# A change to a kernel

A Trainium2 kernel in raw Bass. Each change is traced through the code before it is run; then its result is given, and at the end why.

## The inputs

From the reference program:

~~~python
D_MODEL = 2048
BATCH = 1
SEQ = 256
DEPTH = 1
DEC_BATCH = 8
DEC_SEQ = 8
PAST_LEN = 2048
PAGE_SIZE = 128
NORM_EPS = 1e-6
RWKV_HEAD_DIM = 64
RWKV_WIDTH = D_MODEL // 2
RWKV_HEADS = RWKV_WIDTH // RWKV_HEAD_DIM
W_LORA = 96
A_LORA = 96
G_LORA = 256
RWKV_PROJ = 3 * RWKV_WIDTH + W_LORA + A_LORA + G_LORA
RWKV_GN_EPS = 64e-5
V_DIM = 128
MLA_WIDTH = D_MODEL - RWKV_WIDTH
MLA_HEADS = MLA_WIDTH // V_DIM
Q_LORA = 512
KV_LORA = 256
NOPE_DIM = 128
ROPE_DIM = 64
ROPE_THETA = 10000.0
MLA_SCALE = (NOPE_DIM + ROPE_DIM) ** -0.5
Q_BLOCK = 128
IN_PROJ = RWKV_PROJ + Q_LORA + KV_LORA + ROPE_DIM
MIX_WIDTH = RWKV_WIDTH + MLA_WIDTH
MEM_TOKENS = 256
MEM_HEADS = 4
MEM_HEAD_DIM = 128
MEM_WIDTH = MEM_HEADS * MEM_HEAD_DIM
MEM_SCALE = MEM_HEAD_DIM ** -0.5
N_GROUPS = 4
EXPERTS_PER_GROUP = 8
N_EXPERTS = N_GROUPS * EXPERTS_PER_GROUP
TOP_K = 2
EXPERT_FF = 512
MOE_BLOCK = 128
kernel_name = "hymba_rwkv7_mla_hmoe_step"
F32 = jnp.float32
~~~

The reference program's inputs, by name, type and shape:

~~~text
x_prompt: float32 [1, 256, 2048]
x_sample: float32 [8, 8, 2048]
mem_prompt: float32 [1, 256, 2048]
cache_kv_latent: float32 [1, 160, 128, 256]
cache_k_rope: float32 [1, 160, 128, 64]
cache_mem_k: float32 [1, 8, 256, 4, 128]
cache_mem_v: float32 [1, 8, 256, 4, 128]
state_rwkv: float32 [1, 8, 16, 64, 64]
state_rwkv_shift: float32 [1, 8, 3520]
page_table: int32 [8, 16]
ln_mix_g: float32 [1, 2048]
w_in: float32 [1, 2048, 4352]
rwkv_mu: float32 [1, 3520]
rwkv_w0: float32 [1, 1024]
rwkv_w_w2: float32 [1, 96, 1024]
rwkv_a0: float32 [1, 1024]
rwkv_w_a2: float32 [1, 96, 1024]
rwkv_w_g2: float32 [1, 256, 1024]
rwkv_k_k: float32 [1, 1024]
rwkv_k_a: float32 [1, 1024]
rwkv_r_k: float32 [1, 16, 64]
rwkv_gn_g: float32 [1, 1024]
rwkv_gn_b: float32 [1, 1024]
mla_q_norm_g: float32 [1, 512]
mla_w_qb: float32 [1, 512, 1536]
mla_kv_norm_g: float32 [1, 256]
mla_w_kvb: float32 [1, 256, 2048]
w_out: float32 [1, 2048, 2048]
ln_mem_g: float32 [1, 2048]
mem_norm_g: float32 [1, 2048]
w_mq: float32 [1, 2048, 512]
w_mk: float32 [1, 2048, 512]
w_mv: float32 [1, 2048, 512]
w_mo: float32 [1, 512, 2048]
ln_moe_g: float32 [1, 2048]
w_router_c: float32 [1, 2048, 4]
b_router_c: float32 [1, 4]
w_router_f: float32 [1, 2048, 32]
b_router_f: float32 [1, 32]
w_gate: float32 [1, 32, 2048, 512]
w_up: float32 [1, 32, 2048, 512]
w_down: float32 [1, 32, 512, 2048]
final_norm_g: float32 [2048]
~~~

## The kernel

This version passes the check below. Parts that the changes do not touch are left out, as marked.

~~~python
import math
from contextlib import ExitStack
import concourse.bass as bass
import numpy as np
from concourse import mybir
F32 = mybir.dt.float32
I32 = mybir.dt.int32
ALU = mybir.AluOpType
ACT = mybir.ActivationFunctionType
AX = mybir.AxisListType
D = 2048
DT = D // 128
SEQ, NB, ND = 256, 8, 8
TILE = (128, 128, NB * ND)
T = sum(TILE)
EPS = 1e-6
RW = 1024
RPROJ = 3 * RW + 96 + 96 + 256
QL, KVL, ROPE = 512, 256, 64
IN_PROJ = RPROJ + QL + KVL + ROPE
MH, NOPE, VD = 8, 128, 128
PAGE, NPG, NPHYS = 128, 16, 160
MLA_SCALE = (NOPE + ROPE) ** -0.5
MEM, MEMH = 256, 4
# ... lines 25 to 30 left out
SLOTS_MAX = T
# ... lines 32 to 94 left out
class Shared:
# ... lines 96 to 110 left out
    def table(self, name):
        at, n = TABLE_AT[name]
        return self.tables_sb[:, at:at + n]
def load_front(nc, d, S):
    with ExitStack() as ctx:
        sb = lambda n, s, t=F32: ctx.enter_context(nc.sbuf_tensor(n, s, t))
        ps = lambda n, s=(128, 512): ctx.enter_context(nc.psum_tensor(n, list(s), F32))
        sem = lambda n: S.semaphore(nc, n)
        rows = sb("vector_rows", [128, 2, 128]); x = sb("x_tokens", [128, 3, D]); prev = sb("prev_rows", [8, RPROJ])
        ss = sb("x_ss", [128, 3]); root = sb("x_root", [128, 3]); inv = sb("x_inv", [128, 3])
        p_r = [ps(f"p_r{i}") for i in range(4)]; p_s = [ps(f"p_s{i}") for i in range(3)]; p_v = ps("p_v")
# ... lines 122 to 267 left out
def project_in(nc, d, S, outs):
    total = len(IN_TILES)
    MIXED = [s for s, (t, _, _) in enumerate(IN_TILES) if t < 28]
    with ExitStack() as ctx:
        sem = lambda n: S.semaphore(nc, "in_" + n)
        sb = lambda n, s, t=F32: ctx.enter_context(nc.sbuf_tensor(n, s, t))
        ps = lambda n: ctx.enter_context(nc.psum_tensor(n, [128, 512], F32))
# ... lines 275 to 303 left out
        with nc.Block() as block:
# ... lines 305 to 319 left out
            def _(pe):
# ... lines 321 to 341 left out
                def sums(j):
                    pe.wait_ge(sq_made, j + 1)
                    pe.wait_ge(nrm_made, j + 1)
                    if j:
                        pe.wait_ge(rooted, j)
                        pe.wait_ge(bonus_made, j)
                    else:
                        pe.wait_ge(z_used, 16)
                    pe.matmul(p_z[0][:, 0:T], S.table("headsum"), sq, start=True, stop=True)
                    pe.matmul(p_z[1][:, 0:T], S.table("headsum"), nrm, start=True, stop=True).then_inc(summed, 1)
# ... lines 352 to 464 left out
                def step(ins):
                    done_[0] += 1
                    ins.then_inc(chain, 1)
                    dve.wait_ge(chain, done_[0])
# ... lines 469 to 534 left out
    both = lambda m, q, e: [((m, q, h), e) for h in range(2)]
# ... lines 536 to 571 left out
def rwkv_heads(nc, d, S, outs, sb):
    with ExitStack() as ctx:
        sem = lambda n: S.semaphore(nc, n)
        ident = S.ident
# ... lines 576 to 578 left out
        S.arena = sb("rw_arena", [128, sum(w for _, w in names)])
        S.at_X, S.at_solve = at["X"], at["solve"]
# ... lines 581 to 597 left out
        rows = {n: x[:, 0:2048].rearrange("p (m n) -> p m n", n=128) for n, x in tok.items()}
# ... lines 599 to 607 left out
        S.nn = flat("X", 0, 4096).rearrange("p (c j n) -> p c j n", c=NCH, j=HP)
        assert at["epos"] == at["cum"] + FULL and HP * 336 >= 2560 and at["tmp"] == at["bb"] + FULL and FULL + 1536 == 4096
        S.y = y = S.al
# ... lines 611 to 616 left out
        bank = [ctx.enter_context(nc.psum_tensor(f"hb{i}", [128, 512], F32)) for i in range(8)]
# ... lines 618 to 643 left out
        with nc.Block() as block:
# ... lines 645 to 710 left out
            def _(pe):
# ... lines 712 to 908 left out
                def chain(c):
# ... lines 910 to 984 left out
            def _(act):
# ... lines 986 to 1057 left out
                for c in range(HP + 1):
# ... lines 1059 to 1075 left out
                    if c < FIN_ROUND:
                        for j in (2 * c, 2 * c + 1):
                            act.activation(k[:, j, :], k[:, j, :], ACT.Identity, bias=S.vec('gn_b')[:, j:j + 1]).then_inc(biased, 1)
# ... lines 1079 to 1081 left out
            def _(dve):
# ... lines 1083 to 1090 left out
                dve.tensor_reduce(DSc[:, :, 0:HP].rearrange("p s j -> p j s"), DSm, AX.X, ALU.add).then_inc(DS_summed, 1)
# ... lines 1092 to 1136 left out
                dve.tensor_tensor(TNS.rearrange("p j (b t) -> p j b t", b=4), Ts[:, :, 0:HP].rearrange("p c j -> p j c").unsqueeze(2).to_broadcast([128, HP, 4, 8]),
                                  S.table("own4").unsqueeze(1).unsqueeze(3).to_broadcast([128, HP, 4, 8]), ALU.mult).then_inc(tns_made, 1)
# ... lines 1139 to 1182 left out
                    done(dve.tensor_tensor(o, o, B(("ch", c))[:, :], ALU.add))
# ... lines 1184 to 1234 left out
def mla_project(nc, d, S, outs):
    with ExitStack() as ctx:
        sb = lambda n, s, t=F32: ctx.enter_context(nc.sbuf_tensor(n, s, t))
        ps = lambda n, s=(128, 512): ctx.enter_context(nc.psum_tensor(n, list(s), F32))
        sem = lambda n: S.semaphore(nc, n)
        w_qb = S.w_qb
        w_ukT = sb("w_ukT", [128, MH, KVL]); w_rope = sb("w_rope", [128, MH // 2, 4, 2 * ROPE]); paired = sem("rope_weights_paired")
        q_nope = sb("q_nope", [128, MH, T]); q_raw = sb("q_raw", [128, MH // 2, T])
        turned_q = sb("turned_q", [128, 2, T]); plain_q = sb("plain_q", [128, 2, T]); turned_k = sb("turned_k", [64, T]); sin_k = sb("sin_k", [64, T])
        sums = sb("feature_sums", [128, 2, T]); root = sb("feature_root", [128, 2, T]); inv = sb("feature_inv", [128, 2, T]); cos_q = sb("cos_q", [128, T]); sin_q = sb("sin_q", [128, T])
        squares = S.q_lat[:, 0, 0:6, :]
        bank = [ps(f"p_proj{i}") for i in range(4)]; p_rot = [ps("p_rot0"), ps("p_rot1")]; p_tok = [ps("p_tok0"), ps("p_tok1")]
# ... lines 1247 to 1261 left out
        with nc.Block() as block:
# ... lines 1263 to 1278 left out
            def _(pool):
# ... lines 1280 to 1285 left out
                pool.tensor_scalar(numbers_f[:, :], numbers_f[:, :], 8.0, S.table("sub_row"), ALU.mult, ALU.add).then_inc(row_steps, 1)
# ... lines 1287 to 1290 left out
            def _(pe):
# ... lines 1292 to 1294 left out
                def rotate(j):
# ... lines 1296 to 1298 left out
                    pe.matmul(p_rot[(j + 1) % 2][:, 0:T], S.table("rot"), q_raw[:, j, :], start=True, stop=True).then_inc(rotated, 1)
                pe.matmul(p_rot[0][0:64, 0:T], S.table("rot")[0:64, 0:64], S.kr[:, :], start=True, stop=True).then_inc(rotated, 1)
                for x in range(2):
                    pe.wait_ge(sums_made, x + 1)
                    pe.matmul(p_tok[x][:, 0:T], S.table("ones"), sums[:, x, :], start=True, stop=True).then_inc(summed, 1)
                pe.wait_ge(gained, 4)
                pe.wait_ge(qb_in[0], 16)
                for j in range(MH // 2):
# ... lines 1307 to 1322 left out
                    if j == UK_AT:
                        pe.wait_ge(kvb_in, 16)
                        for g in range(4):
                            k = at["uk", g]
                            free(k)
                            for hh in range(2):
                                for ci in range(2):
                                    ins = pe.transpose(bank[k % 4][:, 256 * hh + 128 * ci:256 * hh + 128 * ci + 128], S.w_kvb[:, ci, 256 * (2 * g + hh):256 * (2 * g + hh) + 128], S.ident)
                            ins.then_inc(produced, 1)
                    if j == TOK_AT:
# ... lines 1333 to 1335 left out
                        for i, n in enumerate(TILE):
                            if i >= 2:
                                pe.wait_ge(tok_copied, 2 * (i - 1))
                            for ci in range(2):
                                pe.transpose(p_tok[i % 2][0:n, 128 * ci:128 * ci + 128], S.c[:, ci, 128 * i:128 * i + n], S.ident)
                            pe.transpose(p_tok[i % 2][0:n, 256:320], S.kp[:, 128 * i:128 * i + n], S.ident[0:64, 0:64]).then_inc(tok_turned, 1)
                pe.wait_ge(copied[0], nth[at["nope", MH - 1]])
                pe.wait_ge(copied[1], nth[at["uk", 3]])
                for h in range(MH):
                    for ci in range(2):
                        k = at["lat", 2 * h + ci]
                        free(k)
                        pe.matmul(bank[k % 4][:, 0:T], w_ukT[:, h, 128 * ci:128 * ci + 128], q_nope[:, h, :], start=True, stop=True).then_inc(produced, 1)
                    if h == 0:
                        rotate(MH // 2 - 1)
# ... lines 1351 to 1357 left out
            def _(dve):
                dve.tensor_tensor(squares[:, 0:4, :], S.qa[:, :, :], S.qa[:, :, :], ALU.mult).then_inc(squared, 1)
                dve.wait_ge(squared, 1)
                dve.tensor_reduce(sums[:, 0, :], squares[:, 0:4, :].rearrange("p t n -> p n t"), AX.X, ALU.add).then_inc(sums_made, 1)
                dve.tensor_tensor(squares[:, 4:6, :], S.kv[:, :, :], S.kv[:, :, :], ALU.mult).then_inc(squared, 1)
                dve.wait_ge(squared, 2)
                dve.tensor_tensor(sums[:, 1, :], squares[:, 4, :], squares[:, 5, :], ALU.add).then_inc(sums_made, 1)
# ... lines 1365 to 1371 left out
                def rope(j):
# ... lines 1373 to 1377 left out
                    for x in range(2):
                        half = slice(64 * x, 64 * x + 64)
                        ins = dve.tensor_tensor(S.q_pe[:, 2 * j + x, :], plain_q[half, j % 2, :], turned_q[half, j % 2, :], ALU.add)
                    ins.then_inc(turned_by, 1)
                def keep_lat(h):
                    k = at["lat", 2 * h]
                    dve.wait_ge(produced, k + 1)
                    dve.tensor_copy(S.q_lat[:, 0, h, :], bank[k % 4][:, 0:T]).then_inc(copied[0], 1)
                def key_rope():
# ... lines 1387 to 1392 left out
                    dve.tensor_tensor(S.kp[:, :], sin_k[:, :], turned_k[:, :], ALU.add).then_inc(key_steps, 1)
# ... lines 1394 to 1397 left out
                def latent(ci):
                    dve.wait_ge(inverted, 2)
                    dve.scalar_tensor_tensor(S.c[:, ci, :], S.kv[:, ci, :], gains_kv[:, ci:ci + 1], inv[:, 1, :], ALU.mult, ALU.mult).then_inc(latents, 1)
                for j in range(MH // 2):
# ... lines 1402 to 1415 left out
                rope(MH // 2 - 1)
                for h in range(1, MH):
                    keep_lat(h)
            @block.scalar
            def _(act):
                for t in range(4):
                    act.activation(S.qn[:, t, :], S.qa[:, t, :], ACT.Copy, scale=gains_q[:, t:t + 1]).then_inc(gained, 1)
                for x, width in enumerate((QL, KVL)):
                    act.wait_ge(summed, x + 1)
                    act.activation(root[:, x, :], p_tok[x][:, 0:T], ACT.Sqrt, bias=S.eps[:, :], scale=1.0 / width).then_inc(rooted, 1)
                for j in range(MH // 2):
# ... lines 1427 to 1431 left out
                    if j == TOK_AT:
                        for i, n in enumerate(TILE):
                            act.wait_ge(tok_turned, i + 1)
                            act.copy(S.c_tok[0:n, i, :], p_tok[i % 2][0:n, 0:256]).then_inc(tok_copied, 1)
                            act.copy(S.kp_tok[0:n, i, :], p_tok[i % 2][0:n, 256:320]).then_inc(tok_copied, 1)
                for h in range(MH):
                    k = at["lat", 2 * h + 1]
                    act.wait_ge(produced, k + 1)
                    act.copy(S.q_lat[:, 1, h, :], bank[k % 4][:, 0:T]).then_inc(copied[1], 1)
def mla_prompt(nc, d, S):
    with ExitStack() as ctx:
        sb = lambda n, s, t=F32: ctx.enter_context(nc.sbuf_tensor(n, s, t))
        ps = lambda n, s=(128, 1024): ctx.enter_context(nc.psum_tensor(n, list(s), F32))
        sem = lambda n: S.semaphore(nc, n)
        score = sb("score_p", [128, 2, 4, SEQ]); prob = sb("prob_p", [128, 2, 4, SEQ]); probT = sb("probT_p", [128, 4, 2, 128])
        stat = sb("stat_p", [128, 4, 4, 4])
        p_s = [ps("pp_s0"), ps("pp_s1")]; p_t = ps("pp_t"); p_o = ps("pp_o")
        scored = sem("p_scored"); masked = sem("p_masked"); chain = sem("p_chain"); bias = sem("p_bias"); exped = sem("p_exped"); norm = sem("p_norm")
        turned = sem("p_turned"); tv = sem("p_turn_v"); ta = sem("p_turn_a"); made = sem("p_made"); ov = sem("p_out_v")
        GROUPS = [(i, q) for i in range(2) for q in range(2)]
        q_own = sb("q_of_samples", [128, 2, NB * 64]); qp_own = sb("qp_of_samples", [64, NB * 64]); q_apart = sem("q_of_samples_made"); q_spread = sem("q_spread")
        with nc.Block() as block:
            @block.sync
            def _(sp):
                sp.wait_ge(q_apart, 2)
                for a in range(4):
                    rows = slice(32 * a, 32 * a + 32)
                    for c in range(4):
                        sp.dma_start(S.q_pairs[c][rows, :], q_own[32 * c:32 * c + 32, :, :].rearrange("p c n -> p (c n)")).then_inc(q_spread, 16)
                sp.wait_ge(q_apart, 3)
                for a in range(4):
                    rows = slice(32 * a, 32 * a + 32)
                    for c in range(2):
                        sp.dma_start(S.q_parts[8 + c][rows, :], qp_own[32 * c:32 * c + 32, :]).then_inc(q_spread, 16)
                sp.wait_ge(q_spread, 16 * 24)
            @block.gpsimd
            def _(pool):
# ... lines 1469 to 1476 stand in the diff
                    i, q = GROUPS[g]
                    w = 128 * (i + 1)
                    if g >= 2:
                        pe.wait_ge(masked, g - 1)
                    for x in range(4):
                        h = 4 * q + x
                        o = p_s[g % 2][:, 256 * x:256 * x + w]
                        for ci in range(2):
                            pe.matmul(o, S.q_lat[:, ci, h, 128 * i:128 * i + 128], S.c[:, ci, 0:w], start=(ci == 0), stop=False)
                        ins = pe.matmul(o, S.q_pe[:, h, 128 * i:128 * i + 128], S.kp[:, 0:w], start=False, stop=True)
                    ins.then_inc(scored, 1)
                scores(0)
                for g, (i, q) in enumerate(GROUPS):
                    if g + 1 < 4:
                        scores(g + 1)
                    pe.wait_ge(norm, g + 1)
                    if g >= 1:
                        pe.wait_ge(tv, g)
                        pe.wait_ge(ta, g)
                    for x in range(4):
                        for b in range(i + 1):
                            ins = pe.transpose(p_t[:, 256 * x + 128 * b:256 * x + 128 * b + 128], prob[:, g % 2, x, 128 * b:128 * b + 128], S.ident)
# ... lines 1499 to 1503 left out
                    for x in range(4):
                        for ci in range(2):
                            for b in range(i + 1):
                                ins = pe.matmul(p_o[:, 512 * ci + 128 * x:512 * ci + 128 * x + 128], S.c_tok[:, b, 128 * ci:128 * ci + 128], probT[:, x, b, :], start=(b == 0), stop=(b == i))
                    ins.then_inc(made, 1)
            @block.vector
            def _(dve):
                done = [0]
                def step(ins):
                    done[0] += 1
                    ins.then_inc(chain, 1)
                    dve.wait_ge(chain, done[0])
                def largest(g):
                    i, w = GROUPS[g][0], 128 * (GROUPS[g][0] + 1)
                    dve.wait_ge(scored, g + 1)
                    src = p_s[g % 2][:, :].rearrange("p (x n) -> p x n", x=4)
                    if i == 1:
                        step(dve.tensor_copy(score[:, g % 2, :, 0:128], src[:, :, 0:128]))
                    dve.tensor_tensor(score[:, g % 2, :, w - 128:w], src[:, :, w - 128:w], S.table("causal").unsqueeze(1).to_broadcast([128, 4, 128]), ALU.add).then_inc(masked, 1)
                    dve.wait_ge(masked, g + 1)
                    step(dve.tensor_reduce(stat[:, 0, g, :], score[:, g % 2, :, 0:w], AX.X, ALU.max))
                    dve.tensor_scalar(stat[:, 1, g, :], stat[:, 0, g, :], -MLA_SCALE, None, ALU.mult).then_inc(bias, 1)
                def normalize(g):
                    w = 128 * (GROUPS[g][0] + 1)
                    dve.wait_ge(exped, 4 * (g + 1))
                    step(dve.reciprocal(stat[:, 3, g, :], stat[:, 2, g, :]))
                    dve.tensor_tensor(prob[:, g % 2, :, 0:w], prob[:, g % 2, :, 0:w], stat[:, 3, g, :].unsqueeze(2).to_broadcast([128, 4, w]), ALU.mult).then_inc(norm, 1)
                def keep_turned(g):
                    i = GROUPS[g][0]
                    dve.wait_ge(turned, g + 1)
                    if g >= 1:
                        dve.wait_ge(made, g)
                    dve.tensor_copy(probT[:, 0:2, 0:i + 1, :], p_t[:, 0:512].rearrange("p (x b n) -> p x b n", x=2, b=2)[:, :, 0:i + 1, :]).then_inc(tv, 1)
                def keep_out(g):
                    i, q = GROUPS[g]
                    dve.wait_ge(made, g + 1)
                    dve.tensor_copy(S.o_lat[:, :, 4 * q:4 * q + 4, 128 * i:128 * i + 128], p_o[:, :].rearrange("p (c x n) -> p c x n", c=2, x=4)).then_inc(ov, 1)
                largest(0)
                normalize(0)
                for g in range(4):
                    if g < 3:
                        largest(g + 1)
                    keep_turned(g)
                    if g < 3:
                        normalize(g + 1)
                    keep_out(g)
            @block.scalar
            def _(act):
                def exponentials(g):
                    w = 128 * (GROUPS[g][0] + 1)
                    act.wait_ge(bias, g + 1)
                    if g >= 2:
                        act.wait_ge(turned, g - 1)
                    for x in range(4):
                        act.activation(prob[:, g % 2, x, 0:w], score[:, g % 2, x, 0:w], ACT.Exp, bias=stat[:, 1, g, x:x + 1], scale=MLA_SCALE,
                                       accum_out=stat[:, 2, g, x:x + 1]).then_inc(exped, 1)
                exponentials(0)
                for g, (i, q) in enumerate(GROUPS):
                    act.wait_ge(turned, g + 1)
                    if g >= 1:
                        act.wait_ge(made, g)
                    act.copy(probT[:, 2:4, 0:i + 1, :], p_t[:, 512:1024].rearrange("p (x b n) -> p x b n", x=2, b=2)[:, :, 0:i + 1, :]).then_inc(ta, 1)
                    if g < 3:
                        exponentials(g + 1)
NBUF = 3
# ... lines 1569 to 1576 stand in the diff
NCB = (KVL + ROPE) // 32
def mla_sample(nc, d, S):
    with ExitStack() as ctx:
        sb = lambda n, s, t=F32: ctx.enter_context(nc.sbuf_tensor(n, s, t))
        ps = lambda n, s=(128, 512): ctx.enter_context(nc.psum_tensor(n, list(s), F32))
        sem = lambda n: S.semaphore(nc, n)
        lat, rope = S.lat, S.rope
        kT = sb("k_blocks", [128, NCB, NPG * 32])
        prob = sb("prob_s", [128, 8, 4, 32]); probT = S.probT_s
# ... lines 1586 to 1593 stand in the diff
            def _(sp):
                sp.wait_ge(scored, NB)
# ... lines 1596 to 1604 stand in the diff
                    for c in parts:
                        pe.wait_ge(key_turned, NCB * b + c + 1)
                        if c == 0 and b:
                            pe.wait_ge(exped, b)
                        for half in range(2):
                            for a in range(4):
                                quad = slice(32 * a, 32 * a + 32)
# ... lines 1612 to 1659 stand in the diff
            def _(dve):
                done = [0]
                def step(ins):
                    done[0] += 1
                    ins.then_inc(chain, 1)
                    dve.wait_ge(chain, done[0])
                def turn_keys(b, parts):
                    for c in parts:
                        if c == 0:
                            dve.wait_ge(S.lat_in[b % NBUF], 16 * (b // NBUF + 1))
                        if c == 8:
                            dve.wait_ge(S.rope_in[b % NBUF], 16 * (b // NBUF + 1))
                        if b:
                            dve.wait_ge(key_used, NCB * (b - 1) + c + 1)
                        src = lat[b % NBUF][:, :, 32 * c:32 * c + 32] if c < 8 else rope[b % NBUF][:, :, 32 * (c - 8):32 * (c - 8) + 32]
                        dve.transpose(kT[:, c, :].rearrange("p (k n) -> p k n", n=32), src).then_inc(key_turned, 1)
# ... lines 1676 to 1685 stand in the diff
                    dve.tensor_scalar(st(4), st(3), -MLA_SCALE, None, ALU.mult)
                    dve.tensor_scalar(st(4, 1), st(3), -MLA_SCALE, None, ALU.mult).then_inc(bias, 1)
                def sums(b):
                    st = lambda k, half=0: stat[64 * half:64 * half + 64, b % 2, k:k + 1]
                    dve.wait_ge(exped, b + 1)
                    step(dve.tensor_copy(st(7), st(5, 1)))
                    step(dve.scalar_tensor_tensor(st(8), st(5), st(7), st(6), ALU.add, ALU.add))
                    step(dve.reciprocal(st(9), st(8)))
# ... lines 1694 to 1707 stand in the diff
                store(NB - 2)
                store(NB - 1)
            @block.scalar
            def _(act):
                def queries(b):
                    if b:
                        act.wait_ge(scored, b)
                    act.copy(qs[:, :, :, :].rearrange("p c h t -> p (c h) t"), S.q_lat[:, :, :, SEQ + ND * b:SEQ + ND * b + ND].rearrange("p c h t -> p (c h) t"))
                    act.copy(qps[:, :, :], S.q_pe[:, :, SEQ + ND * b:SEQ + ND * b + ND]).then_inc(q_ready, 1)
# ... lines 1717 to 1731 stand in the diff
                    act.activation(o_rows[:, :], p_o[:, 0:KVL], ACT.Copy, scale=stat[:, b % 2, 9:10]).then_inc(rows, 1)
                queries(0)
                for b in range(NB):
                    if b >= 2:
                        scale_rows(b - 2)
                    if b:
                        copies(b - 1)
                    exponentials(b)
                    if b + 1 < NB:
                        queries(b + 1)
                scale_rows(NB - 2)
                copies(NB - 1)
                scale_rows(NB - 1)
def memory_weights(d, c):
    if c < 8:
        return d[('w_mk', 'w_mv')[c // 4]][0].rearrange("(t p) n -> p t n", p=128)[:, 4 * (c % 4):4 * (c % 4) + 4, :]
    return d['w_mq'][0].rearrange("(t p) n -> p t n", p=128)[:, :, 128 * (c - 8):128 * (c - 8) + 128]
def weight_view(raw, c):
    return raw.rearrange("p (t n) -> p t n", t=4 if c < 8 else DT)
def heads_out(nc, d, S):
    w = d['w_out'][0].rearrange("(t p) n -> p t n", p=128)
    with ExitStack() as ctx:
        sem = lambda n: S.semaphore(nc, "ho_" + n)
        sb = lambda n, s, t=F32: ctx.enter_context(nc.sbuf_tensor("ho_" + n, s, t))
        ps = lambda n: ctx.enter_context(nc.psum_tensor("ho_" + n, [128, 512], F32))
# ... lines 1757 to 1759 left out
        p_uv = [ps(f"uv{i}") for i in range(4)]; acc = [ps(f"acc{i}") for i in range(4)]
        uv_made = sem("uv_made"); x_high = sem("x_high"); x_low = sem("x_low"); w_high = sem("w_high"); w_low = sem("w_low"); done = sem("done"); added = sem("added")
        xT_in = sem("xT_in")
        with nc.Block() as block:
            @block.sync
            def _(sp):
# ... lines 1766 to 1769 left out
                sp.wait_ge(uv_made, MH)
# ... lines 1771 to 1781 left out
            def _(pe):
                for h in range(MH):
                    if h >= 4:
                        pe.wait_ge(x_low, 8 + h - 3)
                    for ci in range(2):
                        ins = pe.matmul(p_uv[h % 4][:, 0:T], S.w_kvb[:, ci, 256 * h + 128:256 * h + 256], S.o_lat[:, ci, h, :], start=(ci == 0), stop=(ci == 1))
# ... lines 1788 to 1806 left out
            def _(act):
# ... lines 1808 to 1815 left out
                for h in range(MH):
# ... lines 1817 to 1821 left out
            def _(dve):
# ... lines 1823 to 1830 left out
                for h in range(MH):
# ... lines 1832 to 1840 left out
def memory_in(nc, d, S, outs):
    PARTS = 12
    with ExitStack() as ctx:
        sb = lambda n, s, t=F32: ctx.enter_context(nc.sbuf_tensor(n, s, t))
        sem = lambda n: S.semaphore(nc, "mi_" + n)
# ... lines 1846 to 1853 left out
        bank = [ctx.enter_context(nc.psum_tensor(f"mi_bank{i}", [128, 512], F32)) for i in range(8)]
# ... lines 1855 to 1857 left out
        mem_squared = sem("mem_squared"); mem_summed = sem("mem_summed"); mem_rooted = sem("mem_rooted"); mem_inverted = sem("mem_inverted"); kv_kept = sem("kv_kept"); k_turned = sem("k_turned"); kT_kept = sem("kT_kept"); out = sem("out")
        x_high = sem("x_high"); x_low = sem("x_low"); x_squared = sem("x_squared"); x_added = sem("x_added"); x_summed = sem("x_summed"); x_rooted = sem("x_rooted"); x_inverted = sem("x_inverted"); q_kept = sem("q_kept")
        with nc.Block() as block:
# ... lines 1861 to 1876 left out
            def _(pe):
                pe.wait_ge(S.mem_in, 16)
                for k in range(8):
                    if k >= 4:
                        pe.wait_ge(mem_low, 2 * (k - 4) + 2)
                    for t in range(2):
                        for i in range(2):
                            ins = pe.transpose(p_t[k % 4][:, 256 * t + 128 * i:256 * t + 128 * i + 128], S.mem_tokens[:, i, 128 * (2 * k + t):128 * (2 * k + t) + 128], S.ident)
                    ins.then_inc(turned, 1)
                for c in range(8):
# ... lines 1887 to 1900 left out
                    if c == 6:
                        pe.wait_ge(kv_kept, 2)
                        for h in range(MEMH):
                            for i in range(2):
                                ins = pe.transpose(p_kt[h // 2][:, 256 * (h % 2) + 128 * i:256 * (h % 2) + 128 * i + 128], mem_k[:, i, 128 * h:128 * h + 128], S.ident)
                            if h % 2:
                                ins.then_inc(k_turned, 1)
                pe.wait_ge(x_added, 8)
                pe.matmul(p_sum[:, 0:T], S.table("ones"), total[:, 0:T], start=True, stop=True).then_inc(x_summed, 1)
# ... lines 1910 to 1928 left out
            def _(act):
# ... lines 1930 to 1944 left out
                def token_root():
                    act.wait_ge(mem_summed, 1)
                    act.activation(mem_root[:, :], mem_sum[:, :], ACT.Sqrt, bias=S.eps[:, :], scale=1.0 / D).then_inc(mem_rooted, 1)
# ... lines 1948 to 1964 left out
                for c in range(2, PARTS):
# ... lines 1966 to 1971 left out
                    if c == 9:
                        act.wait_ge(x_summed, 1)
                        act.activation(x_root, p_sum[:, 0:T], ACT.Sqrt, bias=S.eps[:, :], scale=1.0 / D).then_inc(x_rooted, 1)
            @block.vector
            def _(dve):
# ... lines 1977 to 2009 left out
                dve.tensor_reduce(mem_sum[:, :], mem_ss[:, :, :], AX.X, ALU.add).then_inc(mem_summed, 1)
                for c in range(2, PARTS):
# ... lines 2012 to 2024 left out
                    if c == 9:
                        for n in range(2):
                            dve.wait_ge(k_turned, n + 1)
# ... lines 2028 to 2035 left out
def memory_attend(nc, d, S):
    with ExitStack() as ctx:
        sb = lambda n, s, t=F32: ctx.enter_context(nc.sbuf_tensor(n, s, t))
        ps = lambda n, s=(128, 1024): ctx.enter_context(nc.psum_tensor(n, list(s), F32))
        sem = lambda n: S.semaphore(nc, n)
# ... lines 2041 to 2045 left out
        o_rows = S.mix[:, :, :].rearrange("p t n -> p (t n)")[:, MEMH * D // 2:MEMH * D // 2 + NB * 128].rearrange("p (b n) -> p b n", b=NB)
        p_a = [ps("pm_a0"), ps("pm_a1")]; p_b = [ps("pm_b0"), ps("pm_b1")]
        S.wmo_in = [sem(f"wmo_in{i}") for i in range(4)]
        k_in = [sem(f"msk_in{b}") for b in range(NB)]; v_in = sem("msv_in"); q_ready = sem("ms_q")
        scored = sem("mp_scored"); chain = sem("mp_chain"); bias = sem("mp_bias"); exped = sem("mp_exped"); norm = sem("mp_norm"); turned = sem("mp_turned"); kept = sem("mp_kept"); made = sem("mp_made"); out = sem("mp_out")
        k_turned = sem("msk_turned"); k_copied = [sem("msk_copied_v"), sem("msk_copied_a")]
        s_scored = sem("ms_scored"); shifted = sem("ms_shifted"); s_exped = sem("ms_exped"); s_turned = sem("ms_turned"); s_kept = [sem("ms_kept_v"), sem("ms_kept_a")]
        s_made = sem("ms_made"); rows = sem("ms_rows"); o_turned = sem("ms_o_turned")
        with nc.Block() as block:
# ... lines 2055 to 2063 left out
            def _(pool):
                pool.memset(q[:, :, :, :], 0.0).then_inc(q_ready, 1)
                pool.wait_ge(q_ready, 1)
                pool.tensor_copy(q[:, :, :, 0:ND].rearrange("p b h t -> p h b t"), S.mem_q[:, :, SEQ:T].rearrange("p h (b t) -> p h b t", b=NB)).then_inc(q_ready, 1)
            @block.tensor
            def _(pe):
                def sample_scores(x):
# ... lines 2071 to 2073 left out
                    ins.then_inc(s_scored, 1)
# ... lines 2075 to 2080 left out
                def prompt_out(i):
# ... lines 2082 to 2085 left out
                    ins.then_inc(made, 1)
# ... lines 2087 to 2092 left out
                for i in range(2):
                    for h in range(MEMH):
                        ins = pe.matmul(p_a[i][:, 256 * h:256 * h + 256], S.mem_q[:, h, 128 * i:128 * i + 128], S.mem_kT[:, h, :], start=True, stop=True)
                    ins.then_inc(scored, 1)
                for b in range(NB):
# ... lines 2098 to 2103 left out
                    ins.then_inc(k_turned, 1)
                pe.wait_ge(q_ready, 2)
                pe.wait_ge(exped, 2 * MEMH)
# ... lines 2107 to 2127 left out
                pe.wait_ge(rows, 1)
                for b in range(NB):
                    ins = pe.transpose(p_a[1][:, 128 * b:128 * b + 128], o_rows[:, b, :], S.ident)
                ins.then_inc(o_turned, 1)
            def copy_keys(eng, copy, b):
                eng.wait_ge(k_turned, b + 1)
                copy(kT[:, b, :, :].rearrange("p h n -> p (h n)"), p_b[b % 2][:, :]).then_inc(k_copied[b % 2], 1)
            @block.vector
            def _(dve):
                done = [0]
                def step(ins):
                    done[0] += 1
                    ins.then_inc(chain, 1)
                    dve.wait_ge(chain, done[0])
                def normalize(i):
                    dve.wait_ge(exped, MEMH * (i + 1))
                    step(dve.reciprocal(stat[:, 3, i, :], stat[:, 2, i, :]))
                    dve.tensor_tensor(prob[:, i, :, :], prob[:, i, :, :], stat[:, 3, i, :].unsqueeze(2).to_broadcast([128, MEMH, MEM]), ALU.mult).then_inc(norm, 1)
                def keep_out(i):
                    dve.wait_ge(made, i + 1)
                    dve.tensor_copy(S.mem_o[:, :, 128 * i:128 * i + 128], p_b[1][:, 512 * i:512 * i + 512].rearrange("p (h n) -> p h n", h=MEMH)).then_inc(out, 1)
                for i in range(2):
                    dve.wait_ge(scored, i + 1)
                    step(dve.tensor_reduce(stat[:, 0, i, :], p_a[i][:, :].rearrange("p (h n) -> p h n", h=MEMH), AX.X, ALU.max))
                    dve.tensor_scalar(stat[:, 1, i, :], stat[:, 0, i, :], -MEM_SCALE, None, ALU.mult).then_inc(bias, 1)
# ... lines 2153 to 2158 left out
                for x in range(2):
                    scores = p_a[x][:, :].rearrange("p (b n) -> p b n", b=4)
                    dve.wait_ge(s_scored, x + 1)
# ... lines 2162 to 2171 left out
                dve.tensor_tensor(o_rows[:, :, :], p_a[0][:, :].rearrange("p (b n) -> p b n", b=NB), stat_s[:, 2, :].unsqueeze(2).to_broadcast([128, NB, 128]), ALU.mult).then_inc(rows, 1)
                dve.wait_ge(o_turned, 1)
# ... lines 2174 to 2205 left out
    before = sum(n for _, _, n in S.still_parts[g][:k])
# ... lines 2207 to 2213 left out
def memory_out_and_route(nc, d, S):
    T = S.T
    with ExitStack() as ctx:
        sb = lambda n, s, t=F32: ctx.enter_context(nc.sbuf_tensor(n, s, t))
        ps = lambda n, s=(128, 512): ctx.enter_context(nc.psum_tensor(n, list(s), F32))
        sem = lambda n: S.semaphore(nc, n)
        w_out = [out_weights(S), sb("w_mo", [128, MEMH, D // 2])]
        w_router, bias, xT, ident = S.w_router, S.router_bias, S.xT, S.ident
# ... lines 2222 to 2226 left out
        stat = sb("stat", [128, 12, 3])
# ... lines 2228 to 2235 left out
        before = S.tables_sb[:, TABLE_W - 128:TABLE_W]
# ... lines 2237 to 2245 left out
        chain = sem("route_chain"); positions = sem("positions"); counted = sem("counted"); rows_made = sem("rows_made"); h3_late = sem("h3_late"); sel_ready = sem("sel_ready"); parked = sem("parked")
# ... lines 2247 to 2282 left out
                def step(ins):
                    done[0] += 1
                    ins.then_inc(consts, 1)
                    pool.wait_ge(consts, done[0])
# ... lines 2287 to 2402 left out
                def step(ins):
                    done[0] += 1
                    ins.then_inc(chain, 1)
                    dve.wait_ge(chain, done[0])
# ... lines 2407 to 2475 left out
def experts(nc, d, S, outs, ident):
    with ExitStack() as ctx:
        sb = lambda n, s, t=F32: ctx.enter_context(nc.sbuf_tensor(n, s, t))
        ps = lambda n, s=(128, 512): ctx.enter_context(nc.psum_tensor(n, list(s), F32))
        sem = lambda n: S.semaphore(nc, n)
# ... lines 2481 to 2501 left out
        largest = lambda eng: eng.value_load(S.most[0:1, 0:1], min_val=1, max_val=SLOTS_MAX)
# ... lines 2503 to 2508 left out
        with nc.Block() as block:
# ... lines 2510 to 2789 left out
            def _(pool):
                last_row = pool.to_reg(2 * T - 1)
# ... lines 2792 to 2812 left out
def build(nc, d, outs):
    with ExitStack() as ctx:
        sb = lambda n, s, t=F32: ctx.enter_context(nc.sbuf_tensor(n, s, t))
        sem = lambda n: ctx.enter_context(nc.semaphore(n))
        S = Shared()
        S.T = T
        S.x2_dram = nc.dram_tensor("x2_dram", [T, D], F32).ap()
        S.xT_dram = nc.dram_tensor("xT_dram", [128, DT * T], F32).ap()
        S.tables_sb = sb("tables_sb", [128, TABLE_W]); S.vectors = sb("vectors", [128, 256]); S.eps = sb("eps", [128, 1])
        S.ident = S.table("ident")
        S.slot_of = sb("slot_of", [128, 2 * SL]); S.no_row = sb("no_row", [128, 1]); S.row_base = sb("row_base", [128, 1]); S.row_of = sb("row_of", [128, 3, NE, 4])
        S.pos_of = sb("pos_of", [128, 3, NE + 1]); S.most = sb("most", [128, 1], I32); S.shift = sb("shift", [128, 1])
        S.shifted = sem("shifted"); S.w_in = [sem(f"w_in_e{g}") for g in range(6)]
# ... lines 2826 to 2833 left out
        S.qa, S.kv, S.kr, S.k, S.sg, S.st_out = part(128, 4, T), part(128, 2, T), part(64, T), part(128, 8, T), part(128, 2, T), part(128, 512)
        at[0] = 0
        S.mem_kT, S.mem_v, S.mem_q = part(128, MEMH, MEM), part(128, 2, 512), part(128, MEMH, T)
        S.mem_o = S.tables_sb[:, TABLE_AT["centre"][0]:TABLE_AT["centre"][0] + MEMH * T].rearrange("p (h n) -> p h n", h=MEMH)
        S.o_lat = low[:, 0:2 * MH * T].rearrange("p (c h n) -> p c h n", c=2, h=MH)
        S.probT_s = low[:, 2 * MH * T:2 * MH * T + 1024].rearrange("p (j n) -> p j n", j=8)
        S.h3 = low[:, :].rearrange("p (i t q) -> p i t q", i=3, t=DT)
        with ExitStack() as c1:
# ... lines 2842 to 2844 left out
            with ExitStack() as c2:
# ... lines 2846 to 2848 left out
                with ExitStack() as c3:
                    sb3 = lambda n, s, t=F32: c3.enter_context(nc.sbuf_tensor(n, s, t))
                    S.xh, S.xl = sb3("x_high", [128, DT, T], FR), sb3("x_low", [128, DT, T], FR); S.raw = [sb3(f"w_in_raw{i}", [128, DT, 128]) for i in range(RAWS)]
                    S.prev = sb3("mix_prev", [128, 28, NB]); S.raw_in = [S.semaphore(nc, f"raw_in{i}") for i in range(RAWS)]
# ... lines 2853 to 2917 left out
~~~

## The check

Each version is built for the chip and then run in the instruction-level simulator with its race detector on. The run must end, and the outputs must be finite and agree with the reference within bounds. A version can fail by a data race, a semaphore race, a deadlock, NaN or inf, wrong values, a read of memory that it has not written, or a refusal by the build. The simulator fills memory that was never written with NaN and refuses most reads of bytes that still belong to an earlier tile. The race detector takes semaphore waits and drains, with what follows from them, as order. Queue order serves between TensorE's matmuls and transposes, except in the row-tile case below; on another engine it does not order a compute instruction's write after an earlier compute instruction's read, whatever the distance. It also counts as data races, when nothing orders them, two engines on one PSUM bank and 32-partition quadrant, reads included; two matmuls from different row tiles of one tiling mode into one bank and quadrant; and two Pool instructions in which different Q7 cores both read or both write the same 16 partitions, the cores being counted from each operand's start partition. A wait on an engine's compute instruction covers its earlier compute instructions. Most reads of SBUF or PSUM bytes last written under another tensor's name are refused, padding included.

## Change 1, to the kernel above

~~~diff
--- before.py
+++ after.py
@@ -1469,8 +1469,9 @@
                 for ci in range(2):
                     pool.tensor_copy(q_own[:, ci, :].rearrange("p (b h t) -> p h b t", b=NB, h=MH), S.q_lat[:, ci, :, SEQ:T].rearrange("p h (b t) -> p h b t", b=NB)).then_inc(q_apart, 1)
                 pool.tensor_copy(qp_own[:, :].rearrange("p (b h t) -> p h b t", b=NB, h=MH), S.q_pe[:, :, SEQ:T].rearrange("p h (b t) -> p h b t", b=NB)).then_inc(q_apart, 1)
+                last_row = pool.to_reg(NPHYS * 8 - 1)
                 for b in range(NBUF):
-                    gather_pages(pool, d, S, b)
+                    gather_pages(pool, d, S, b, last_row)
             @block.tensor
             def _(pe):
                 def scores(g):
@@ -1569,8 +1570,7 @@
 def page_buffers(nc, S, sb):
     S.lat = [sb(f"lat{i}", [128, NPG, KVL]) for i in range(NBUF)]; S.rope = [sb(f"rope{i}", [128, NPG, ROPE]) for i in range(NBUF)]
     S.lat_in = [S.semaphore(nc, f"lat_in{i}") for i in range(NBUF)]; S.rope_in = [S.semaphore(nc, f"rope_in{i}") for i in range(NBUF)]
-def gather_pages(pool, d, S, b):
-    last_row = NPHYS * 8 - 1
+def gather_pages(pool, d, S, b, last_row):
     for cache, dst, signal in ((d['cache_kv_latent'][0], S.lat, S.lat_in), (d['cache_k_rope'][0], S.rope, S.rope_in)):
         pool.indirect_dma_start(out=dst[b % NBUF][:, :, :].rearrange("p k n -> p (k n)"), out_offset=None, in_=cache.rearrange("i (r k) n -> (i r) (k n)", r=8),
                                 in_offset=bass.IndirectOffsetOnAxis(ap=S.page_rows[:, b:b + 1], axis=0), bounds_check=last_row, oob_is_err=False).then_inc(signal[b % NBUF], 16)
@@ -1586,8 +1586,9 @@
         new = sb("new_scores", [64, 64]); p_new = sb("p_new", [64, 64]); p_newT = sb("p_newT", [64, 64])
         stat = sb("stat_s", [128, 2, 10]); o_rows = sb("o_rows", [128, KVL])
         qs = sb("q_of_sample", [128, 2, MH, ND]); qps = sb("qp_of_sample", [64, MH, ND]); q_ready = sem("sq_ready")
-        p_s = ps("ps_s", (128, 2048))[:, :].rearrange("p (a n) -> p a n", a=4)[:, :, 0:256]; p_pt = ps("ps_pt", (128, 1024)); p_n = ps("ps_n"); p_o = ps("ps_o")
-        key_turned = sem("k_turned"); key_used = sem("k_used"); scored = sem("s_scored"); chain = sem("s_chain"); bias = sem("s_bias"); masked = sem("s_masked")
+        score_banks = ps("ps_s", (128, 2048))[:, :].rearrange("p (a n) -> p a n", a=4); p_s, p_n = score_banks[:, :, 0:256], score_banks[0:64, 0, 256:320]
+        p_pt = ps("ps_pt", (128, 1024)); p_r = ps("ps_r"); p_o = ps("ps_o")
+        key_turned = sem("k_turned"); key_used = sem("k_used"); scored = sem("s_scored"); chain = sem("s_chain"); bias = sem("s_bias")
         exped = sem("s_exped"); p_turned = sem("s_p_turned"); p_copied = sem("s_p_copied"); new_copied = sem("s_new_copied"); made = sem("s_made"); inverted = sem("s_inverted"); rows = sem("s_rows"); o_turned = sem("s_o_turned"); stored = sem("s_kept")
         with nc.Block() as block:
             @block.sync
@@ -1596,9 +1597,10 @@
                 sp.dma_start(S.raw_out, d['w_out'][0].rearrange("(t p) n -> p t n", p=128)[:, :, 0:128]).then_inc(S.raw_out_in[0], 16)
             @block.gpsimd
             def _(pool):
+                last_row = pool.to_reg(NPHYS * 8 - 1)
                 for b in range(NBUF, NB):
                     pool.wait_ge(made, b - NBUF + 1)
-                    gather_pages(pool, d, S, b)
+                    gather_pages(pool, d, S, b, last_row)
             @block.tensor
             def _(pe):
                 def past(b, parts):
@@ -1612,48 +1614,49 @@
                                 ins = pe.matmul(p_s[64 * half:64 * half + 64, a, :], S.q_parts[c][quad, 64 * b:64 * b + 64], kT[quad, c, 256 * half:256 * half + 256], start=(c == 0), stop=(c == NCB - 1))
                         ins.then_inc(key_used, 1)
                 def new_keys(b):
-                    if b:
-                        pe.wait_ge(masked, b)
                     pe.wait_ge(q_ready, b + 1)
                     for ci in range(2):
-                        pe.matmul(p_n[0:64, 0:64], qs[:, ci, :, :].rearrange("p h t -> p (h t)"), S.c[:, ci, SEQ:T], start=(ci == 0), stop=False)
-                    pe.matmul(p_n[0:64, 0:64], qps[:, :, :].rearrange("p h t -> p (h t)"), S.kp[:, SEQ:T], start=False, stop=True).then_inc(scored, 1)
+                        pe.matmul(p_n, qs[:, ci, :, :].rearrange("p h t -> p (h t)"), S.c[:, ci, SEQ:T], start=(ci == 0), stop=False)
+                    pe.matmul(p_n, qps[:, :, :].rearrange("p h t -> p (h t)"), S.kp[:, SEQ:T], start=False, stop=True).then_inc(scored, 1)
+                def turn_rows(b):
+                    pe.wait_ge(rows, b + 1)
+                    if b:
+                        pe.wait_ge(stored, b)
+                    for ci in range(2):
+                        ins = pe.matmul(p_r[:, 64 * ci:64 * ci + 64], o_rows[:, 128 * ci:128 * ci + 128], S.table("eye2"), start=True, stop=True)
+                    ins.then_inc(o_turned, 1)
                 def turn_probabilities(b):
                     pe.wait_ge(exped, b + 1)
+                    if b:
+                        pe.wait_ge(rows, b)
+                    pe.transpose(p_o[0:64, 384:448], p_new[:, :], S.ident[0:64, 0:64]).then_inc(p_turned, 1)
                     if b:
                         pe.wait_ge(p_copied, 2 * b)
                     for j in range(8):
                         ins = pe.transpose(p_pt[:, 128 * j:128 * j + 128], prob[:, j, :, :].rearrange("p a k -> p (a k)"), S.ident)
-                        if j == 3:
+                        if j % 4 == 3:
                             ins.then_inc(p_turned, 1)
-                    if b:
-                        pe.wait_ge(stored, b)
-                    pe.transpose(p_o[0:64, 384:448], p_new[:, :], S.ident[0:64, 0:64]).then_inc(p_turned, 1)
                 def values(b):
+                    pe.wait_ge(new_copied, b + 1)
                     for j in range(8):
                         if j % 4 == 0:
                             pe.wait_ge(p_copied, 2 * b + j // 4 + 1)
-                        if j == 0:
-                            pe.wait_ge(new_copied, b + 1)
                         for half in range(2):
-                            pe.matmul(p_o[64 * half:64 * half + 64, 0:KVL], probT[:, j, 64 * half:64 * half + 64], lat[b % NBUF][:, 8 * half + j, :], start=(j == 0), stop=(j == 7 and half == 1))
-                    pe.matmul(p_o[0:64, 0:KVL], p_newT[:, :], S.c_tok[0:64, 2, :], start=False, stop=True).then_inc(made, 1)
-                def turn_rows(b):
-                    pe.wait_ge(rows, b + 1)
-                    for ci in range(2):
-                        ins = pe.matmul(p_o[:, 256 + 64 * ci:256 + 64 * ci + 64], o_rows[:, 128 * ci:128 * ci + 128], S.table("eye2"), start=True, stop=True)
-                    ins.then_inc(o_turned, 1)
+                            pe.matmul(p_o[64 * half:64 * half + 64, 0:KVL], probT[:, j, 64 * half:64 * half + 64], lat[b % NBUF][:, 8 * half + j, :], start=(j == 0), stop=False)
+                    for half in range(2):
+                        ch = slice(128 * half, 128 * half + 128)
+                        ins = pe.matmul(p_o[64 * half:64 * half + 64, ch], p_newT[:, :], S.c_tok[0:64, 2, ch], start=False, stop=True)
+                    ins.then_inc(made, 1)
                 for b in range(NB):
-                    past(b, range(0, 6))
+                    past(b, range(NCB))
+                    new_keys(b)
                     if b >= 2:
                         turn_rows(b - 2)
-                    past(b, range(6, NCB))
-                    new_keys(b)
                     if b:
                         turn_probabilities(b - 1)
                         values(b - 1)
+                turn_probabilities(NB - 1)
                 turn_rows(NB - 2)
-                turn_probabilities(NB - 1)
                 values(NB - 1)
                 turn_rows(NB - 1)
             @block.vector
@@ -1676,10 +1679,8 @@
                 def largest(b):
                     st = lambda k, half=0: stat[64 * half:64 * half + 64, b % 2, k:k + 1]
                     dve.wait_ge(scored, b + 1)
-                    dve.wait_ge(exped, b)
-                    dve.tensor_tensor(new[:, :], p_n[0:64, 0:64], S.table("own_causal")[0:64, 64 * b:64 * b + 64], ALU.add).then_inc(masked, 1)
-                    step(dve.tensor_reduce(stat[:, b % 2, 0:1], p_s, AX.XY, ALU.max))
-                    dve.wait_ge(masked, b + 1)
+                    dve.tensor_reduce(stat[:, b % 2, 0:1], p_s, AX.XY, ALU.max)
+                    step(dve.tensor_tensor(new[:, :], p_n, S.table("own_causal")[0:64, 64 * b:64 * b + 64], ALU.add))
                     dve.tensor_copy(st(1), st(0, 1))
                     step(dve.tensor_reduce(st(2), new[:, :], AX.X, ALU.max))
                     step(dve.scalar_tensor_tensor(st(3), st(0), st(1), st(2), ALU.max, ALU.max))
@@ -1694,14 +1695,14 @@
                     dve.tensor_copy(st(9, 1), st(9)).then_inc(inverted, 1)
                 def store(b):
                     dve.wait_ge(o_turned, b + 1)
-                    dve.tensor_copy(S.o_lat[:, :, :, SEQ + ND * b:SEQ + ND * b + ND], p_o[:, 256:384].rearrange("p (c h t) -> p c h t", c=2, h=MH)).then_inc(stored, 1)
+                    dve.tensor_copy(S.o_lat[:, :, :, SEQ + ND * b:SEQ + ND * b + ND], p_r[:, 0:128].rearrange("p (c h t) -> p c h t", c=2, h=MH)).then_inc(stored, 1)
                 turn_keys(0, range(NCB))
                 for b in range(NB):
+                    if b:
+                        sums(b - 1)
+                    largest(b)
                     if b >= 2:
                         store(b - 2)
-                    largest(b)
-                    if b:
-                        sums(b - 1)
                     if b + 1 < NB:
                         turn_keys(b + 1, range(NCB))
                 sums(NB - 1)
@@ -1717,15 +1718,15 @@
                 def exponentials(b):
                     act.wait_ge(bias, b + 1)
                     if b:
-                        act.wait_ge(p_turned, 2 * b)
+                        act.wait_ge(p_turned, 3 * b)
                     act.activation(prob[:, :, :, :].rearrange("p j a k -> p a j k"), p_s.rearrange("p a (j k) -> p a j k", k=32), ACT.Exp, bias=stat[:, b % 2, 4:5], scale=MLA_SCALE, accum_out=stat[:, b % 2, 5:6])
                     act.activation(p_new[:, :], new[:, :], ACT.Exp, bias=stat[0:64, b % 2, 4:5], scale=MLA_SCALE, accum_out=stat[0:64, b % 2, 6:7]).then_inc(exped, 1)
                 def copies(b):
-                    act.wait_ge(p_turned, 2 * b + 1)
-                    act.copy(probT[:, 0:4, :].rearrange("p j n -> p (j n)"), p_pt[:, 0:512]).then_inc(p_copied, 1)
-                    act.wait_ge(p_turned, 2 * b + 2)
+                    act.wait_ge(p_turned, 3 * b + 1)
                     act.copy(p_newT[:, :], p_o[0:64, 384:448]).then_inc(new_copied, 1)
-                    act.copy(probT[:, 4:8, :].rearrange("p j n -> p (j n)"), p_pt[:, 512:1024]).then_inc(p_copied, 1)
+                    for u in range(2):
+                        act.wait_ge(p_turned, 3 * b + 2 + u)
+                        act.copy(probT[:, 4 * u:4 * u + 4, :].rearrange("p j n -> p (j n)"), p_pt[:, 512 * u:512 * u + 512]).then_inc(p_copied, 1)
                 def scale_rows(b):
                     act.wait_ge(made, b + 1)
                     act.wait_ge(inverted, b + 1)
~~~

### Trace

1. The hunks, in order.
   - Prompt pool block: adds `last_row = pool.to_reg(NPHYS * 8 - 1)` (160*8-1 = 1279) and passes it to `gather_pages`.
   - `gather_pages`: takes `last_row` as a parameter.
   - Sample allocations: `ps_s` keeps its 4 banks. `p_n` becomes bank 0, partitions 0:64, columns 256:320. `ps_n` goes, `ps_r` comes, `masked` goes.
   - Sample pool block: the same `to_reg`.
   - PE: `new_keys` loses its `masked` wait. `turn_rows` writes `p_r` and waits `stored`. `turn_probabilities` turns `p_new` first, with three `p_turned` increments. `values` splits the new-token product by half. The loop order changes.
   - DVE: `largest` loses its `exped` and `masked` waits. `store` reads `p_r`. The order becomes sums, largest, store.
   - ACT: `p_turned` counts go from 2 to 3 per sample, and the `p_newT` copy goes first.

2. Names and space. Banks are 4 + 2 + 1 + 1 = 8, all of PSUM, as many as before. `score_banks[0:64, 0, 256:320]` is [64, 64], inside bank 0 and clear of the `p_s` columns 0:256. Every printed use of `p_n` in the sample code is rewritten, and no printed line there still names `masked`. Both printed callers of `gather_pages` pass the new argument. Lines left out might hold another caller, but samples 0..2 and 3..7 are already all eight. The register is made on the Pool engine that uses it, inside each block, and `experts` also calls `pool.to_reg` for a `last_row`.

3. Does `new_keys` spoil the scores in bank 0? `past(b, range(NCB))` finishes all ten blocks first, and then `start=(ci == 0)` clears only bits, over bank 0 quadrants 0 and 1. The Trainium skill's PSUM page says that `first_mm` clears bits and not data. The scores stay as data, and nothing adds to them again before `past(b+1)` starts with `start=(c == 0)`. The three matmuls into 256:320 overwrite and then add twice. The value is right.

4. Do row tiles clash in bank 0? `past` uses K=32 tiles, with row tile `a` going only to bank `a`, so bank 0 sees only row tile 0. `new_keys` uses K=128 twice, then K=64 from row 0. These are different tiling modes, and all of them contain rows 0:32. No two different row tiles of one mode meet there.

5. Who else touches bank 0? DVE reads `p_s` and `p_n` in `largest(b)` after `scored` >= b+1. ACT reads `p_s` after `bias` >= b+1, which comes later on DVE than both reads. PE returns in `past(b+1)`, where at c == 0 it waits `exped` >= b+1. That follows `bias` b+1 and so both DVE reads. For b=1, `exped` >= 1 precedes any write, and `new_keys(1)` is later still. The removed `masked` wait is replaced by that one.

6. `largest` after the removals. `new` is rewritten while `exponentials(b-1)` might read it? `sums(b-1)` now stands first and waits `exped` >= b; at b=0 there is no earlier reader. The unstepped `tensor_reduce` into column 0 is followed by `step(dve.tensor_tensor(...))`, whose chain wait covers the earlier instruction before `dve.tensor_copy(st(1), st(0, 1))` reads. DVE's own earlier read of `new`, the reduce into `st(2)`, was stepped in the previous call. `stat` column 4 at this parity was last read by `exponentials(b-2)`, also covered.

7. Other `stat` columns. `sums(b+1)` rewrites column 9, which `scale_rows(b-1)` reads. ACT issues `scale_rows(b-1)` before `exponentials(b+1)`, and `sums(b+1)` waits `exped` >= b+2, which covers it. Column 5 is written by `exponentials(b)` after `bias` >= b+1, past `sums(b-1)` and therefore `sums(b-2)`.

8. Bank `p_o`. `turn_probabilities(b)` waits `rows` >= b, so `scale_rows(b-1)` has read columns 0:256 before the transpose writes 384:448. The transpose gives `p_turned` 3b+1, and ACT copies. PE meanwhile writes only `p_pt` (in the tail `p_r` too), and `values(b)` opens with `new_copied` >= b+1. `scale_rows(b)` reads after `made` b+1, and PE next enters this bank behind `rows` b+1. No two engines meet there.

9. `p_pt` and the counts. For b=0 the increments are 1 (`p_new`), 2 (j=3) and 3 (j=7); for b=3 they are 10, 11 and 12. `copies(3)` waits 10, 11 and 12; `exponentials(4)` waits 12. ACT reads the first `p_pt` bank while PE fills the second. The next round waits `p_copied` >= 2b. `probT` and `p_newT` are rewritten after 3b+1, which PE issues after `values(b-1)`.

10. `values` arithmetic. The new-token product now adds columns 0:128 into partitions 0:64 and columns 128:256 into partitions 64:128. Is half of it lost? `turn_rows` multiplies all 128 partitions by `eye2`; its [128, 64] use sums the two halves in the passing code, where the new part sat in the lower half alone. Each column block still gets it exactly once. The bits under both targets were set by j=0..7 in every quadrant, so the adds accumulate. K=64 rows 0:63 to output partition 64 is row tile 0, column tile 64, a legal position. `p_newT` and `c_tok` both start at partition 0. Some regions never see `stop=True`; the skill's PSUM page says that flag has no observable effect on hardware.

11. `p_r` and `o_rows`. `turn_rows(b)` waits `stored` >= b, so `store(b-1)` has read. Both matmuls start at disjoint columns and need no later accumulation. `o_rows` has one buffer: `scale_rows(b+1)` waits `made` >= b+2, and PE issues `turn_rows(b)` before `values(b+1)`. At the tail `turn_rows(6)` stands before `values(7)`, so this holds there too.

12. Deadlock, middle trip b=4. PE `past(4)` needs `exped` 4 and keys turned in DVE trip 3. `new_keys(4)` needs `queries(4)` from ACT trip 3. `turn_rows(2)` needs `rows` 3 from ACT `scale_rows(2)`, which needs `made` 3 (PE trip 3) and `inverted` 3 (DVE trip 3), and `stored` 2 from `store(1)` in DVE trip 3. DVE `sums(3)` needs `exped` 4; `largest(4)` needs `scored` 5; `store(2)` needs `o_turned` 3, with no need of DVE trip 4. ACT `copies(3)` needs PE trip 4, then `exponentials(4)` needs `bias` 5. No cycle.

13. First trips and tail. At b=2 `turn_rows(0)` waits `rows` 1 and skips `stored`. After the loop, `turn_probabilities(7)` needs `exped` 8 and `rows` 7; ACT gives `scale_rows(6)` from `made` 7 and `inverted` 7. `values(7)` follows `copies(7)`. `scale_rows(7)` needs `inverted` 8 from `sums(7)`, which precedes the stores. `turn_rows(7)` needs `stored` 7 from `store(6)`, already fed by `turn_rows(6)`. Everything ends.

14. Page buffers. Pool waits `made` >= b-2 before refilling slot b%3. That follows `values(b-3)` and, through `exped` and `scored`, the DVE key turns. The SP load after `scored` 8 may now run before `turn_rows(5)`. That call reads only `o_rows` and `eye2`; where `raw_out` lies is left out.

15. Weighing. No fault was found. The riskiest new access is `p_n` inside score bank 0, closed by `pe.wait_ge(exped, b)` at c == 0 in `past`. The forecast is a pass. What remains open is the register bound and the accumulation regions with no `stop=True`.

Verdict before the run: it passes the check (chance of passing: 87 in 100).

### Result

The version passed the check. It also gave the right result on a Trainium2 chip.

## Why change 1 passed

A near version failed with a data race:

~~~text
PsumBankConflict: PSUM bank conflict (core 0): DVE READ(ps_r) and the earlier PE WRITE(ps_r) both use PSUM bank 6, partitions 0-31, and nothing orders them: the earlier instruction is PE instruction #4118 and engine DVE is only synchronized with PE instructions through #4109.
Prior Instruction I-6998 :  PE Matmult wait:S[s_new_copied]>=1 out=[dt.float32@ps_r_set+128:[[512, 64], [1, 64]]] in=[dt.float32@tables_sb_set:[[3712, 64], [1, 64]], dt.float32@p_new_set:[[64, 64], [1, 64]]] start_tensor_calc=True stop_tensor_calc=True is_transpose=True tile_size=(64, 64) tile_position=(0, 0)  update:S[s_p_turned]++1
[cut]
~~~

From that version to this one (the hunks that bear on the fault; one other is left out):

~~~diff
--- before.py
+++ after.py
@@ -1623,5 +1623,4 @@
                     if b:
                         pe.wait_ge(stored, b)
-                        pe.wait_ge(new_copied, b + 1)
                     for ci in range(2):
                         ins = pe.matmul(p_r[:, 64 * ci:64 * ci + 64], o_rows[:, 128 * ci:128 * ci + 128], S.table("eye2"), start=True, stop=True)
@@ -1630,15 +1629,14 @@
                     pe.wait_ge(exped, b + 1)
                     if b:
+                        pe.wait_ge(rows, b)
+                    pe.transpose(p_o[0:64, 384:448], p_new[:, :], S.ident[0:64, 0:64]).then_inc(p_turned, 1)
+                    if b:
                         pe.wait_ge(p_copied, 2 * b)
                     for j in range(8):
                         ins = pe.transpose(p_pt[:, 128 * j:128 * j + 128], prob[:, j, :, :].rearrange("p a k -> p (a k)"), S.ident)
-                        if j == 3:
+                        if j % 4 == 3:
                             ins.then_inc(p_turned, 1)
-                    if b:
-                        pe.wait_ge(new_copied, b)
-                    pe.transpose(p_r[0:64, 128:192], p_new[:, :], S.ident[0:64, 0:64]).then_inc(p_turned, 1)
                 def values(b):
-                    if b:
-                        pe.wait_ge(rows, b)
+                    pe.wait_ge(new_copied, b + 1)
                     for j in range(8):
                         if j % 4 == 0:
@@ -1722,15 +1719,13 @@
                     act.wait_ge(bias, b + 1)
                     if b:
-                        act.wait_ge(p_turned, 2 * b)
+                        act.wait_ge(p_turned, 3 * b)
                     act.activation(prob[:, :, :, :].rearrange("p j a k -> p a j k"), p_s.rearrange("p a (j k) -> p a j k", k=32), ACT.Exp, bias=stat[:, b % 2, 4:5], scale=MLA_SCALE, accum_out=stat[:, b % 2, 5:6])
                     act.activation(p_new[:, :], new[:, :], ACT.Exp, bias=stat[0:64, b % 2, 4:5], scale=MLA_SCALE, accum_out=stat[0:64, b % 2, 6:7]).then_inc(exped, 1)
                 def copies(b):
-                    act.wait_ge(p_turned, 2 * b + 1)
-                    act.copy(probT[:, 0:4, :].rearrange("p j n -> p (j n)"), p_pt[:, 0:512]).then_inc(p_copied, 1)
-                    act.wait_ge(p_turned, 2 * b + 2)
-                    act.copy(probT[:, 4:8, :].rearrange("p j n -> p (j n)"), p_pt[:, 512:1024]).then_inc(p_copied, 1)
-                    if b:
-                        act.wait_ge(stored, b)
-                    act.copy(p_newT[:, :], p_r[0:64, 128:192]).then_inc(new_copied, 1)
+                    act.wait_ge(p_turned, 3 * b + 1)
+                    act.copy(p_newT[:, :], p_o[0:64, 384:448]).then_inc(new_copied, 1)
+                    for u in range(2):
+                        act.wait_ge(p_turned, 3 * b + 2 + u)
+                        act.copy(probT[:, 4 * u:4 * u + 4, :].rearrange("p j n -> p (j n)"), p_pt[:, 512 * u:512 * u + 512]).then_inc(p_copied, 1)
                 def scale_rows(b):
                     act.wait_ge(made, b + 1)
~~~

The new-token probabilities needed a PSUM home that no unordered engine reads. This version puts them in `p_o[0:64, 384:448]`, a bank that only PE and ACT touch. `pe.wait_ge(rows, b)` stands before the transpose, so `scale_rows(b-1)` has finished reading columns 0:256. `pe.wait_ge(new_copied, b + 1)` stands before `values(b)`, so ACT has copied the result out. Bank `p_r` then holds only the `turn_rows` output, which `store` reads after `o_turned`, with `stored` ordering the next overwrite.

The near version wrote `pe.transpose(p_r[0:64, 128:192], p_new[:, :], ...)` into the bank that `store` reads. Its guard, `pe.wait_ge(new_copied, b)`, orders PE behind ACT's `copies(b-1)`, and through the `stored` wait there at most behind `store(b-2)`; it does not order PE behind `store(b-1)`. In PE trip 2, `turn_rows(0)` raises `o_turned`, eight `p_pt` transposes follow, and then the `p_new` transpose for b=1. The message fits: its PE instruction waits `s_new_copied` >= 1 and is #4118, while DVE is synchronized through #4109, likely the last `turn_rows(0)` matmul. The DVE read is likely `store(0)`. The columns are disjoint, but the rule, from the check's text, the message and the Trainium skill's PSUM page, goes by bank and quadrant. The skill page makes such an overlap in time a hardware error; no chip run of the near version is shown.

The trace in hindsight. The forecast was right. Step 8 decides it: `rows` >= b before the transpose and `new_copied` >= b+1 before `values(b)` keep PE and ACT apart in `p_o`. Step 11 completes it with `stored` for `p_r`. 

Step 15 ranked `p_n` in score bank 0 as the riskiest access. Step 5 closes that soundly, but the near run shows the slip happened over the place of the `p_new` transpose. The result settles, for this kernel, the doubts in step 15: the register passed as `bounds_check` and the accumulation regions with no `stop=True` were accepted, and the chip result was right. Step 14 left `raw_out` open because its lines are left out; the simulator reported nothing there.

To carry over. When a change moves a small PE result into a spare part of a PSUM bank, list every engine that reads any column of that bank and find the wait that orders PE against each of them; a wait on the engine that copies the new result does not cover another engine's reader unless the copying engine had waited for that reader before its copy.
